# A change to a kernel

A Trainium2 kernel in Tile. Each change is traced through the code before it is run; then its result is given, and at the end why.

## The inputs

From the reference program:

~~~python
D_MODEL = 2048
BATCH = 1
SEQ = 256
DEPTH = 2
DEC_BATCH = 8
DEC_SEQ = 1
PAST_LEN = 2048
PAGE_SIZE = 128
N_MIXERS = 2
N_CONV_LAYERS = (DEPTH + 1) // N_MIXERS
N_HGRN_LAYERS = DEPTH // N_MIXERS
D_CONV = D_MODEL
CONV_WIDTH = 31
HGRN_EXPAND = 128
HGRN_HEADS = D_MODEL // HGRN_EXPAND
HGRN_DK = HGRN_EXPAND
HGRN_DV = D_MODEL // HGRN_HEADS
CHUNK = 64
D_FF = 5632
FFN_WIDTH = 3
EPS = 1e-6
kernel_name = "hybrid_conformer_hgrn2_convffn_step"
_drawn_inputs = setup_inputs
def setup_inputs(seed: int = 0) -> dict:
    key = jax.random.key(seed)
    ks = jax.random.split(key, 32)
    def nrm(k, shape, scale):
        return jax.random.normal(k, shape, dtype=jnp.float32) * scale
    D = D_MODEL
    return {
        'x_prompt': nrm(ks[0], (BATCH, SEQ, D), 1.0),
        'x_sample': nrm(ks[1], (DEC_BATCH, DEC_SEQ, D), 1.0),
        'state_conv': nrm(ks[2], (N_CONV_LAYERS, DEC_BATCH, CONV_WIDTH - 1, D_CONV), 0.5),
        'state_hgrn': nrm(ks[3], (N_HGRN_LAYERS, DEC_BATCH, HGRN_HEADS, HGRN_DK, HGRN_DV), 0.3),
        'state_ffn': nrm(ks[4], (DEPTH, DEC_BATCH, FFN_WIDTH - 1, 2 * D_FF), 1.0),
        'norm_mix': 1.0 + nrm(ks[5], (DEPTH, D), 0.02),
        'norm_ffn': 1.0 + nrm(ks[6], (DEPTH, D), 0.02),
        'norm_final': 1.0 + nrm(ks[7], (D,), 0.02),
        'conv_w_pw1': nrm(ks[8], (N_CONV_LAYERS, D, 2 * D_CONV), D ** -0.5),
        'conv_b_pw1': nrm(ks[9], (N_CONV_LAYERS, 2 * D_CONV), 0.02),
        'conv_w_dw': nrm(ks[10], (N_CONV_LAYERS, CONV_WIDTH, D_CONV), CONV_WIDTH ** -0.5),
        'conv_b_dw': nrm(ks[11], (N_CONV_LAYERS, D_CONV), 0.02),
        'conv_ln_g': 1.0 + nrm(ks[12], (N_CONV_LAYERS, D_CONV), 0.02),
        'conv_ln_b': nrm(ks[13], (N_CONV_LAYERS, D_CONV), 0.02),
        'conv_w_pw2': nrm(ks[14], (N_CONV_LAYERS, D_CONV, D), D_CONV ** -0.5),
        'conv_b_pw2': nrm(ks[15], (N_CONV_LAYERS, D), 0.02),
        'hgrn_w_q': nrm(ks[16], (N_HGRN_LAYERS, D, HGRN_HEADS * HGRN_DK), D ** -0.5),
        'hgrn_w_f': nrm(ks[17], (N_HGRN_LAYERS, D, HGRN_HEADS * HGRN_DK), D ** -0.5),
        'hgrn_w_i': nrm(ks[18], (N_HGRN_LAYERS, D, HGRN_HEADS * HGRN_DV), D ** -0.5),
        'hgrn_w_g': nrm(ks[19], (N_HGRN_LAYERS, D, D), D ** -0.5),
        'hgrn_w_o': nrm(ks[20], (N_HGRN_LAYERS, D, D), D ** -0.5),
        'hgrn_lb_raw': nrm(ks[21], (N_HGRN_LAYERS, HGRN_HEADS * HGRN_DK), 1.0),
        'hgrn_norm_g': 1.0 + nrm(ks[22], (N_HGRN_LAYERS, D), 0.02),
        'ffn_w_up': nrm(ks[23], (DEPTH, D, 2 * D_FF), D ** -0.5),
        'ffn_w_dw': nrm(ks[24], (DEPTH, FFN_WIDTH, 2 * D_FF), FFN_WIDTH ** -0.5),
        'ffn_b_dw': nrm(ks[25], (DEPTH, 2 * D_FF), 0.02),
        'ffn_w_down': nrm(ks[26], (DEPTH, D_FF, D), D_FF ** -0.5),
    }
def setup_inputs(seed=0):
    import zlib
    import numpy as np
    out = dict(_drawn_inputs(seed))
    spreads = {}
    factors = {'norm_final': 7.904,
     'conv_ln_g': 3.535,
     'conv_ln_b': 3.67,
     'hgrn_norm_g': 22.235,
     'ffn_b_dw': 2.981,
     'norm_ffn': 2.761,
     'conv_b_pw2': 4.614}
    for name, (base, spread) in spreads.items():
        noise = np.random.default_rng([zlib.crc32(name.encode()), seed]).standard_normal(out[name].shape)
        drawn = base * np.exp(spread * noise) if base else spread * noise
        out[name] = __import__('jax').numpy.asarray(drawn.astype(out[name].dtype))
    for name, factor in factors.items():
        out[name] = (out[name] * factor).astype(out[name].dtype)
    return out
~~~

## The kernel

This version passes the check below. Parts that the changes do not touch are left out, as marked.

~~~python
from contextlib import ExitStack
from itertools import zip_longest
import concourse.bass as bass
import concourse.tile as tile
from concourse import mybir
from concourse._compat import with_exitstack
F32 = mybir.dt.float32
F32R = mybir.dt.float32r
I32 = mybir.dt.int32
AF = mybir.ActivationFunctionType
ALU = mybir.AluOpType
AX = mybir.AxisListType
PSUM = bass.MemoryType.PSUM
DRAM = bass.MemoryType.DRAM
P = 128
D = 2048
KT = D // P
SEQ = 256
NB = 8
T = SEQ + NB
CW = 31
HEADS = 16
DFF = 5632
FT = DFF // P
CHUNKS = 4
FC = FT // CHUNKS
EPS = 1e-6
LV = [0, 1, 2, 4, 8, 16, 32]
_FIELDS = [
# ... lines 30 to 33 left out
COL, NPAR = {}, 0
for _n, _w in _FIELDS:
    COL[_n] = NPAR
    NPAR += _w
SPLIT = {KT + i for i in range(5, KT)} | {6, 8, 10, 12}
NATIVE = {("pw1", n) for n in range(2 * KT) if n not in SPLIT} | {("pw2", 0), ("pw2", 1), ("ho", 0)}
AHEAD = 2
LOADS = 4
TAPS, TAPS_NEXT, TAPS_LAST = (8, 18, CW), (12, 24, CW), (7, 13, 19)
FAR_PE = TAPS_LAST[2]
B = 32
NL = len(LV) - 1
GATE_AFTER = (3, 4, 6, 7, 9, 10, 12, 13, 15)
HGRN, _g = [], 0
for _h in range(HEADS):
    HGRN += [("hf", _h), ("hq", _h), ("hi", _h)]
    if _h in GATE_AFTER:
        HGRN.append(("hg", _g))
        _g += 1
HGRN += [("hg", _h) for _h in range(_g, HEADS)]
@with_exitstack
def kernel_body(ctx: ExitStack, tc: tile.TileContext, a: dict):
    nc = tc.nc
    vec, act, pe, pool = nc.vector, nc.scalar, nc.tensor, nc.gpsimd
    ctx.enter_context(tc.manual_schedule(engines={mybir.EngineType.PE, mybir.EngineType.Activation, mybir.EngineType.DVE, mybir.EngineType.Pool}))
    cp = ctx.enter_context(tc.tile_pool(name="cp", bufs=1))
    sp = ctx.enter_context(tc.tile_pool(name="sp", bufs=1))
    wp = ctx.enter_context(tc.tile_pool(name="wp", bufs=3))
    ps = None
    def bank(name):
        return ps.tile([P, 512], F32, tag="pt", name=name)
    def stat_bank(name):
        return bank(name) if conv else ps.tile([P, 512], F32, tag="st", name=name, bufs=1)
    xall = cp.tile([P, KT, T], F32, tag="x", name="x")
    x = [xall[:, k, :] for k in range(KT)]
    par = cp.tile([P, NPAR], F32, tag="par", name="par")
    cst = cp.tile([P, P + len(LV) * 64], F32, tag="cst", name="cst")
    ones = cp.tile([P, P], F32, tag="ones", name="ones")
    vec.memset(ones, 1.0)
    near = COL["w_dw"]
    nc.sync.dma_start(par[:, :near], a["par"][:, :near])
    ident = cst[:, :P]
    def pcol(name, i):
        c = COL[name] + i
        return par[:, c : c + 1]
    order = []
    for i in range(KT):
        order += [("pw1", KT + i), ("pw1", i)]
    order += [("pw2", i) for i in range(KT)]
    def ffn_order(layer):
        ups = [[(f"up{layer}", j) for f in range(c * FC, c * FC + FC) for j in (f, FT + f)] for c in range(CHUNKS)]
        dns = [[(f"dn{layer}", c * KT + n) for n in range(KT)] for c in range(CHUNKS)]
        seq = ups[0]
        for c in range(1, CHUNKS):
            seq = seq + ups[c] + dns[c - 1]
        return seq + dns[-1]
# ... lines 90 to 93 left out
    raw, parts = {}, {}
    cnt = dict(load=0, hi=0, lo=0, use=0)
    def depth(key):
        return FC if key[0].startswith("dn") else KT
    def load(between=None):
        if cnt["load"] < len(order):
            key = order[cnt["load"]]
            w = wp.tile([P, KT, P], F32, tag="w", name=f"w_{key[0]}_{key[1]}")
            src = a[key[0]][key[1]].rearrange("p (k m) -> p k m", m=P)
            if between is None:
                nc.sync.dma_start(w[:, : depth(key), :], src)
            else:
                for k in range(0, KT, 4):
                    between(k)
                    nc.sync.dma_start(w[:, k : k + 4, :], src[:, k : k + 4, :])
            raw[key] = w
            cnt["load"] += 1
    def split_hi():
        if cnt["hi"] < len(order):
            key = order[cnt["hi"]]
            cnt["hi"] += 1
            if key in NATIVE:
                parts[key] = (raw.pop(key), None)
                return
            kk = depth(key)
            wh = wp.tile([P, KT, P], F32R, tag="wh", name=f"wh_{key[0]}_{key[1]}")
            act.copy(wh[:, :kk, :], raw[key][:, :kk, :])
            parts[key] = (wh, None)
    def split_lo():
        if cnt["lo"] < len(order):
            key = order[cnt["lo"]]
            cnt["lo"] += 1
            if key in NATIVE:
                return
            kk = depth(key)
            wl = wp.tile([P, KT, P], F32R, tag="wl", name=f"wl_{key[0]}_{key[1]}")
            wh = parts[key][0]
            vec.tensor_tensor(out=wl[:, :kk, :], in0=raw.pop(key)[:, :kk, :], in1=wh.bitcast(F32)[:, :kk, :], op=ALU.subtract)
            parts[key] = (wh, wl)
    def upto(what, fn, i):
        while cnt[what] < min(i, len(order)):
            fn()
    todo = [([], [], []) for _ in range(12)]
    def later(slots, fn, last=False, first=False):
        todo[slots][0 if first else 2 if last else 1].append(fn)
    def turn():
        todo.append(([], [], []))
        return todo.pop(0)
    def flush():
        for _ in range(len(todo)):
            for fns in turn():
                for fn in fns:
                    fn()
    def step(pt, ww, k, last, rhs, full):
        wh, wl = ww
        if wl is None:
            pe.matmul(pt[:, :T], wh[:, k, :], full[k], start=(k == 0), stop=last)
            return
        rh, rl = rhs[k]
        pe.matmul(pt[:, :T], wh[:, k, :], rh, start=(k == 0), stop=False)
        pe.matmul(pt[:, :T], wh[:, k, :], rl, start=False, stop=False)
        pe.matmul(pt[:, :T], wl[:, k, :], rh, start=False, stop=last)
    def slot(keys, rhs, full=None, ahead=AHEAD):
        upto("hi", split_hi, cnt["use"] + len(keys))
        upto("lo", split_lo, cnt["use"] + len(keys))
        pts = []
        for key in keys:
            assert order[cnt["use"]] == key, (order[cnt["use"]], key)
            cnt["use"] += 1
            pts.append((bank(f"p_{key[0]}_{key[1]}"), parts.pop(key)))
        upto("load", load, cnt["use"] - 1 + LOADS)
        for k in range(depth(keys[0])):
            for pt, ww in pts:
                step(pt, ww, k, k == depth(keys[0]) - 1, rhs, full)
        begin, early, late = turn()
        for fn in begin:
            fn()
        upto("hi", split_hi, cnt["use"] + ahead)
        for fn in early:
            fn()
        upto("lo", split_lo, cnt["use"] + ahead)
        for fn in late:
            fn()
        return [pt for pt, _ in pts]
    def rsqrt_steps(y, v, t):
        yi = y.bitcast(I32)
        yield vec.tensor_scalar(out=yi, in0=v.bitcast(I32), scalar1=1, scalar2=None, op0=ALU.arith_shift_right)
        yield vec.tensor_scalar(out=yi, in0=yi, scalar1=-1.0, scalar2=float(0x5F3759DF), op0=ALU.mult, op1=ALU.add)
        for _ in range(3):
            yield vec.tensor_tensor(out=t, in0=v, in1=y, op=ALU.mult)
            yield vec.scalar_tensor_tensor(out=t, in0=t, scalar=-0.5, in1=y, op0=ALU.mult, op1=ALU.mult)
            yield vec.scalar_tensor_tensor(out=y, in0=t, scalar=1.5, in1=y, op0=ALU.add, op1=ALU.mult)
    def rsqrt(y, v, t):
        for _ in rsqrt_steps(y, v, t):
            pass
    class Stats:
        def __init__(self, name, apart=False):
            self.name, self.n, self.apart = name, 0, apart
            self.y = sp.tile([P, T], F32, tag="rstd", name=f"rstd_{name}", bufs=2)
        def square(self, src):
            sq = sp.tile([P, T], F32, tag="sq", name=f"sq_{self.name}_{self.n}", bufs=3)
            act.activation(sq, src, AF.Square)
            return sq
        def add(self, sq):
            self.last = sq
            if self.n == KT - 1 and self.apart:
                return
            if self.n == 0:
                self.acc = sp.tile([P, T], F32, tag="acc", name=f"acc_{self.name}")
                self.first = sq
            else:
                vec.tensor_tensor(out=self.acc, in0=self.first if self.n == 1 else self.acc, in1=sq, op=ALU.add)
            self.n += 1
        def finish(self, pt=None):
            if pt is None:
                pt = stat_bank(f"st_{self.name}")
                pe.matmul(pt[:, :T], ones, self.acc, start=True, stop=True)
            v = sp.tile([P, T], F32, tag="nv", name=f"nv_{self.name}")
            t = sp.tile([P, T], F32, tag="nt", name=f"nt_{self.name}")
            vec.tensor_scalar(out=v, in0=pt[:, :T], scalar1=1.0 / D, scalar2=EPS, op0=ALU.mult, op1=ALU.add)
            rsqrt(self.y, v, t)
    def high(k, src, name, scale=None, h=None):
        if h is None:
            h = sp.tile([P, T], F32R, tag=f"h{k}", name=f"h_{name}_{k}")
        if scale is None:
            act.copy(h, src)
        else:
            act.activation(h, src, AF.Identity, scale=scale)
        return h
    def low(k, src, h, name, scale=None, lo=None):
        if lo is None:
            lo = sp.tile([P, T], F32R, tag=f"l{k}", name=f"l_{name}_{k}")
        if scale is None:
            vec.tensor_tensor(out=lo, in0=src, in1=h.bitcast(F32), op=ALU.subtract)
        else:
            vec.scalar_tensor_tensor(out=lo, in0=src, scalar=scale, in1=h.bitcast(F32), op0=ALU.mult, op1=ALU.subtract)
        return h, lo
    def residual(n, pt, st, hl, name, scale, bias=None):
        hold = {}
        def add():
            if bias is None:
                vec.tensor_tensor(out=x[n], in0=x[n], in1=pt[:, :T], op=ALU.add)
            else:
                vec.scalar_tensor_tensor(out=x[n], in0=pt[:, :T], scalar=bias, in1=x[n], op0=ALU.add, op1=ALU.add)
            if st is not None:
                hold["sq"] = st.square(x[n])
            if hl is not None:
                hl.append(high(n, x[n], name, scale(n)))
            elif st is not None:
                act.activation(x[n], x[n], AF.Identity, scale=pcol("norm_final", n))
        def rest():
            if hl is not None:
                hl[n] = low(n, x[n], hl[n], name, scale(n))
            if st is not None:
                st.add(hold["sq"])
        later(0, add)
        later(0, rest, last=True)
    lb = cp.tile([P, KT], F32, tag="lb", name="lb")
    lbc = cp.tile([P, KT], F32, tag="lbc", name="lbc")
    def lower_bounds():
        r = par[:, COL["lb_raw"] : COL["lb_raw"] + KT].unsqueeze(2)
        e = cp.tile([P, KT, 1], F32, tag="e", name="e")
        vec.tensor_reduce(out=lb, in_=r, axis=AX.X, op=ALU.max)
        vec.tensor_tensor(out=e, in0=r, in1=lb.unsqueeze(2), op=ALU.subtract)
        act.activation(e, e, AF.Exp)
        vec.tensor_reduce(out=lb, in_=e, axis=AX.X, op=ALU.add)
        vec.reciprocal(lb, lb)
        vec.tensor_tensor(out=e, in0=e, in1=lb.unsqueeze(2), op=ALU.mult)
        vec.tensor_tensor(out=lb, in0=e[:, :, 0], in1=e[:, :, 0], op=ALU.subtract)
        vec.tensor_scalar(out=lbc, in0=lb, scalar1=-1.0, scalar2=1.0, op0=ALU.mult, op1=ALU.add)
    with ExitStack() as ph:
        gp = ph.enter_context(tc.tile_pool(name="gp", bufs=1))
        ps = ph.enter_context(tc.tile_pool(name="ps_conv", bufs=3, space=PSUM))
        conv = True
        cstate = gp.tile([P, KT, CW - 1, NB], F32, tag="cstate", name="cstate")
        lower_bounds()
        load(lambda k: nc.sync.dma_start(xall[:, k : k + 4, :], a["x"][:, k : k + 4, :]))
        upto("load", load, 2)
        nc.sync.dma_start(par[:, near:], a["par"][:, near:])
        upto("load", load, 3)
        nc.sync.dma_start(cstate, a["cs"])
        st = Stats("mix0")
        xr = []
        for k in range(KT):
            sq = st.square(x[k])
            t = sp.tile([P, T], F32, tag=f"h{k}", name=f"xr{k}")
            vec.tensor_scalar(out=t, in0=x[k], scalar1=pcol("norm_mix", k), scalar2=None, op0=ALU.mult)
            st.add(sq)
            xr.append(t)
        csum = gp.tile([P, KT, NB], F32, tag="csum", name="csum")
        ulast = gp.tile([P, KT, CW - 1 + NB], F32, tag="ulast", name="ulast")
        wall = par[:, COL["w_dw"] : COL["w_dw"] + KT * CW].rearrange("p (k j) -> p k j", j=CW)
        def conv_state():
            vec.tensor_tensor(out=cstate, in0=cstate, in1=wall[:, :, : CW - 1].unsqueeze(3).to_broadcast((P, KT, CW - 1, NB)),
                              op=ALU.mult)
            vec.tensor_reduce(out=csum, in_=cstate.rearrange("p k j b -> p k b j"), axis=AX.X, op=ALU.add)
        NM = 3
        c, m = [], {}
        def square(i):
            sq = m["sq", i] = sp.tile([P, T], F32, tag="sq", name=f"sq_ln_{i}", bufs=3)
            act.activation(sq, c[i], AF.Square)
        def summed(i):
            sq = m.pop(("sq", i))
            if i == 0:
                both = ps.tile([P, 2, SEQ], F32, tag="dq", name="dq", bufs=1)
                for r, z in enumerate("dq"):
                    m[z] = both[:, r, :], gp.tile([P, NB], F32, tag=z + "sum", name=z + "sum")
                    pool.memset(m[z][1], 0.0)
            for z, t in zip("dq", (c[i], sq)):
                own, tail = m[z]
                if i == 0:
                    vec.tensor_copy(own, t[:, :SEQ])
                else:
                    vec.tensor_tensor(out=own, in0=own, in1=t[:, :SEQ], op=ALU.add)
                pool.tensor_tensor(out=tail, in0=tail, in1=t[:, SEQ:], op=ALU.add)
        def sigmoid(i, pg):
            sg = m["sg", i] = gp.tile([P, T], F32, tag="sg", name=f"sg{i}", bufs=2)
            if i == 0:
                vec.tensor_tensor(out=sg, in0=pg[:, :T], in1=st.y, op=ALU.mult)
                pg = sg
            act.activation(sg, pg[:, :T], AF.Sigmoid, bias=pcol("b_pw1", KT + i))
        def glu(i, pa):
            sg = m.pop(("sg", i))
            u = gp.tile([P, T], F32, tag="u", name=f"u{i}", bufs=3)
            if i == 0:
                vec.tensor_tensor(out=u, in0=pa[:, :T], in1=st.y, op=ALU.mult)
                pa = u
            vec.scalar_tensor_tensor(out=u, in0=pa[:, :T], scalar=pcol("b_pw1", i), in1=sg, op0=ALU.add, op1=ALU.mult)
            m[i] = u
        def weight(i, d):
            return pcol("w_dw", i * CW + CW - 1 - d)
        def tap(i, dst, d, first):
            vec.scalar_tensor_tensor(out=dst[:, d - first : SEQ - first], in0=m[i][:, : SEQ - d], scalar=weight(i, d),
                                     in1=dst[:, d - first : SEQ - first], op0=ALU.mult, op1=ALU.add)
        def begin_sums(i):
            u, last = m[i], i == KT - 1
            odd_from, top, end = TAPS_LAST if last else TAPS_NEXT if i == KT - 2 else TAPS
            even = m["even", i] = ps.tile([P, 512], F32, tag="even", name=f"even{i}", bufs=2)[:, :T]
            odd = m["odd", i] = ps.tile([P, 512], F32, tag="odd", name=f"odd{i}", bufs=2)[:, odd_from:SEQ]
            act.activation(even, u, AF.Identity, scale=weight(i, 0), bias=pcol("b_dw", i))
            act.activation(odd, u[:, : SEQ - odd_from], AF.Identity, scale=weight(i, odd_from))
            ci = gp.tile([P, T], F32, tag=f"c{i}", name=f"c{i}")
            c.append(ci)
            m["products", i] = list(range(top, end))
            near = [d for d in range(1, odd_from)], [d for d in range(odd_from + 1, top)]
            m["taps", i] = [t for pair in zip_longest(*near) for t in ((even, pair[0], 0), (odd, pair[1], odd_from)) if t[1]]
        def open_far(i):
            far = m["far", i] = gp.tile([P, SEQ], F32, tag="far", name=f"far{i}", bufs=2)
            if i < NM:
                pool.memset(far, 0.0)
            else:
                act.mul(far, m["m0"][:, :SEQ], -1.0)
        def keep_last(i):
            act.copy(ulast[:, i, :], m[i][:, SEQ - CW + 1 :])
        def products(i, n):
            for d in m["products", i][:n]:
                z = gp.tile([P, SEQ - TAPS_LAST[1]], F32, tag="z", name=f"z{i}_{d}", bufs=6)[:, : SEQ - d]
                act.activation(z, m[i][:, : SEQ - d], AF.Identity, scale=weight(i, d))
                far = m["far", i][:, d:]
                pool.tensor_tensor(out=far, in0=far, in1=z, op=ALU.add)
            m["products", i] = m["products", i][n:]
        def taps(i, n):
            for t in m["taps", i][:n]:
                tap(i, *t)
            m["taps", i] = m["taps", i][n:]
        def end_sums(i):
            assert not m.pop(("taps", i)) and not m.pop(("products", i))
            even, odd, far = m.pop(("even", i)), m.pop(("odd", i)), m.pop(("far", i))
            near = SEQ - odd.shape[-1]
            vec.tensor_tensor(out=c[i][:, :SEQ], in0=even[:, :SEQ], in1=far, op=ALU.add)
            vec.tensor_tensor(out=c[i][:, SEQ:], in0=even[:, SEQ:], in1=csum[:, i, :], op=ALU.add)
            vec.tensor_tensor(out=c[i][:, near:SEQ], in0=odd, in1=c[i][:, near:SEQ], op=ALU.add)
            if i == KT - 1:
                vec.tensor_tensor(out=c[i][:, FAR_PE:SEQ], in0=m["pt"][:, FAR_PE:SEQ], in1=c[i][:, FAR_PE:SEQ], op=ALU.add)
        diag = {}
        def diagonals():
            free = gp.tile([P, CW - FAR_PE, P], F32, tag="cstate", name="diag")
            for d in range(FAR_PE, CW):
                diag[d] = free[:, d - FAR_PE, :]
                act.activation(diag[d], ident, AF.Identity, scale=weight(KT - 1, d))
        def diagonal_taps():
            u = m[KT - 1]
            pt = m["pt"] = bank("p_taps")
            for d in range(FAR_PE, CW):
                pe.matmul(pt[:, d:SEQ], diag[d], u[:, : SEQ - d], start=(d == FAR_PE), stop=(d == CW - 1))
        def centre():
            pm = bank("pm0")
            pe.matmul(pm[:, :T], ones, c[0], start=True, stop=True)
            m["m0"] = gp.tile([P, T], F32, tag="m0", name="m0")
            act.mul(m["m0"], pm[:, :T], 1.0 / P)
            later_tiles = csum[:, NM:, :]
            vec.tensor_tensor(out=later_tiles, in0=later_tiles, in1=m["m0"][:, SEQ:].unsqueeze(1).to_broadcast((P, KT - NM, NB)), op=ALU.subtract)
        def catch_up(j):
            vec.tensor_tensor(out=c[j], in0=c[j], in1=m["m0"], op=ALU.subtract)
            square(j)
        def collected():
            for z in "dq":
                own = gp.tile([P, T], F32, tag=z + "all", name=z + "all")
                act.copy(own[:, :SEQ], m[z][0])
                act.copy(own[:, SEQ:], m[z][1])
                m[z] = own
        xg = []
        def normalise():
            st.finish()
            for k in range(KT):
                g = gp.tile([P, T], F32, tag=f"xg{k}", name=f"xg{k}")
                vec.tensor_tensor(out=g, in0=xr[k], in1=st.y, op=ALU.mult)
                xg.append(g)
        xhl = []
        def high_parts(half):
            xhl.extend(high(k, xg[k], "xg") for k in range(half * KT // 2, (half + 1) * KT // 2))
        def low_parts(half):
            for k in range(half * KT // 2, (half + 1) * KT // 2):
                xhl[k] = low(k, xg[k], xhl[k], "xg")
        later(0, normalise, last=True)
        later(2, conv_state, last=True)
        for half in range(2):
            later(5 + half, lambda half=half: high_parts(half), last=True)
            later(7 + half, lambda half=half: low_parts(half), last=True)
        for i in range(KT):
            first = i == 0
            if i == 1:
                nc.sync.dma_start(cst, a["cst"])
                nc.sync.dma_start(a["o_conv_old"], a["cs"][:, :, 1:, :])
            pg, = slot([("pw1", KT + i)], xhl, xr if first else xg)
            later(0, lambda i=i, pg=pg: sigmoid(i, pg), first=True)
            pa, = slot([("pw1", i)], xhl, xr if first else xg, ahead=AHEAD if i < KT - 1 else 0)
            later(0, lambda i=i, pa=pa: (glu(i, pa), begin_sums(i)), first=True)
            if i >= NM + 2:
                later(0, lambda i=i: summed(i - 1 if i == KT - 1 else i - 2), first=True)
            if i == KT - 1:
                later(0, diagonal_taps)
                later(0, lambda i=i: (products(i, CW), taps(i, CW), collected(), keep_last(i), end_sums(i), square(i)), last=True)
                continue
            if i < NM:
# ... lines 429 to 431 left out
            later(0, lambda i=i: (products(i, 7), taps(i, 8)))
            later(1, lambda i=i: (products(i, CW if i == KT - 2 else 4), keep_last(i), taps(i, CW)))
            if i > 0:
                later(1, lambda i=i: end_sums(i - 1))
            if i > NM:
                later(1, lambda i=i: square(i - 1), last=True)
            if i == KT - 2:
                later(1, lambda i=i: (end_sums(i), square(i), summed(i - 1)), last=True)
            if i == NM - 1:
                later(1, centre, last=True)
# ... lines 442 to 449 left out
        flush()
        nc.sync.dma_start(a["o_conv_new"], ulast)
        upto("load", load, cnt["use"] + 3)
        mu = gp.tile([P, T], F32, tag="m0", name="mu")
        var = sp.tile([P, T], F32, tag="nv", name="var")
        tmp = sp.tile([P, T], F32, tag="nt", name="tmp")
        rl = sp.tile([P, T], F32, tag="rstd", name="rstd_ln", bufs=2)
        p1 = bank("p_mu")
        p2 = bank("p_var")
        for pt, own, last in (p1, m["d"], c[-1]), (p2, m["q"], m["sq", KT - 1]):
            pe.matmul(pt[:, :T], ones, own, start=True, stop=False)
            pe.matmul(pt[:, :T], ones, last, start=False, stop=True)
        act.activation(tmp, p1[:, :T], AF.Square, scale=1.0 / D)
        act.mul(mu, p1[:, :T], 1.0 / D)
        vec.scalar_tensor_tensor(out=var, in0=p2[:, :T], scalar=1.0 / D, in1=tmp, op0=ALU.mult, op1=ALU.subtract)
        vec.tensor_scalar(out=var, in0=var, scalar1=EPS, scalar2=None, op0=ALU.add)
        upto("hi", split_hi, cnt["use"] + 3)
        halves = [tuple(z[:, lo : lo + T // 2] for z in (rl, var, tmp)) for lo in (0, T // 2)]
        for _ in zip(*[rsqrt_steps(*z) for z in halves]):
            pass
        hl = []
        lows = gp.tile([P, KT, T], F32R, tag="cstate", name="lows")
        for i in range(KT):
            vec.tensor_tensor(out=c[i], in0=c[i], in1=mu, op=ALU.subtract)
            vec.tensor_tensor(out=c[i], in0=c[i], in1=rl, op=ALU.mult)
            act.activation(c[i], c[i], AF.Silu, scale=pcol("ln_g", i), bias=pcol("ln_b", i))
            hl.append(high(i, c[i], "ln", h=gp.tile([P, T], F32R, tag=f"xg{i}", name=f"h_ln_{i}")))
            if i == KT // 2:
                upto("lo", split_lo, cnt["use"] + 3)
        def lowers():
            for i in range(KT):
                hl[i] = low(i, c[i], hl[i], "ln", lo=lows[:, i, :])
        later(0, lowers)
        st = Stats("ffn0")
        nxt = []
        for g in [[0, 1]] + [[n] for n in range(2, KT)]:
            pts = slot([("pw2", n) for n in g], hl, c)
            for n, pt in zip(g, pts):
                residual(n, pt, st, nxt, "ffn0", lambda k: pcol("norm_ffn", k), pcol("b_pw2", n))
        flush()
        hl = nxt
    ps = ctx.enter_context(tc.tile_pool(name="ps", bufs=6, space=PSUM))
    conv = False
    def conv_ffn(layer, hl, rs, scale):
        rstd = rs.y
        with ExitStack() as ph:
            fp = ph.enter_context(tc.tile_pool(name="fp", bufs=2))
            f1 = ph.enter_context(tc.tile_pool(name="f1", bufs=1))
            old = [f1.tile([P, 2 * FT, NB], F32, tag=f"old{r}", name=f"old{layer}_{r}") for r in range(2)]
            pre = f1.tile([P, 2 * FT, NB], F32, tag="pre", name=f"pre{layer}")
            new = f1.tile([P, 2 * FT, 2 + NB], F32, tag="new", name=f"new{layer}")
            wv = par[:, COL["ffn_w"] + layer * 2 * FT * 3 : COL["ffn_w"] + (layer + 1) * 2 * FT * 3].rearrange(
                "p (j r) -> p j r", r=3)
            for r in range(2):
                nc.sync.dma_start(old[r], a["fs"][layer, r])
            nc.sync.dma_start(a["o_ffn_old"][layer], old[1])
            def state():
                vec.tensor_tensor(out=pre, in0=old[0], in1=wv[:, :, 0:1].to_broadcast((P, 2 * FT, NB)), op=ALU.mult)
                vec.tensor_tensor(out=old[0], in0=old[1], in1=wv[:, :, 1:2].to_broadcast((P, 2 * FT, NB)), op=ALU.mult)
                vec.tensor_tensor(out=pre, in0=pre, in1=old[0], op=ALU.add)
            later(0, rs.finish, last=True)
            later(0, state, last=True)
            def half(j, which):
                pt, = slot([(f"up{layer}", j)], hl)
                h = fp.tile([P, T], F32, tag="h" + which, name=f"H{layer}_{j}")
                cc = fp.tile([P, T], F32, tag="c" + which, name=f"C{layer}_{j}")
                def evac():
                    vec.tensor_tensor(out=h, in0=pt[:, :T], in1=rstd, op=ALU.mult)
                    act.activation(cc, h, AF.Identity, scale=wv[:, j, 2:3], bias=pcol("ffn_b", layer * 2 * FT + j))
                    act.copy(new[:, j, :], h[:, SEQ - 2 :])
                def conv():
                    for d in (1, 2):
                        vec.scalar_tensor_tensor(out=cc[:, d:SEQ], in0=h[:, : SEQ - d], scalar=wv[:, j, 2 - d : 3 - d],
                                                 in1=cc[:, d:SEQ], op0=ALU.mult, op1=ALU.add)
                    vec.tensor_tensor(out=cc[:, SEQ:], in0=cc[:, SEQ:], in1=pre[:, j, :], op=ALU.add)
# ... lines 525 to 527 left out
            def up(f):
                gh = fp.tile([P, T], F32R, tag="gh", name=f"gh{layer}_{f}", bufs=2 * FC)
                gl = fp.tile([P, T], F32R, tag="gl", name=f"gl{layer}_{f}", bufs=2 * FC)
                cg = half(f, "g")
                later(1, lambda: act.activation(cg, cg, AF.Silu))
                cu = half(FT + f, "u")
                def gate():
                    vec.tensor_tensor(out=cu, in0=cg, in1=cu, op=ALU.mult)
                    act.copy(gh, cu)
                later(1, gate)
                later(1, lambda: vec.tensor_tensor(out=gl, in0=cu, in1=gh.bitcast(F32), op=ALU.subtract), last=True)
                return gh, gl
            st = Stats(f"after{layer}", apart=scale is None)
            nxt = None if scale is None else []
            def down(ch, g):
                end = ch == CHUNKS - 1
                for n in range(KT):
                    pt, = slot([(f"dn{layer}", ch * KT + n)], g)
                    residual(n, pt, st if end else None, nxt if end else None, f"after{layer}", scale)
# ... lines 547 to 557 left out
    hl, st = conv_ffn(0, hl, st, lambda k: pcol("norm_mix", KT + k))
    with ExitStack() as ph:
        hp = ph.enter_context(tc.tile_pool(name="hp", bufs=2))
        h1 = ph.enter_context(tc.tile_pool(name="h1", bufs=1))
        dp = ph.enter_context(tc.tile_pool(name="dp", bufs=2, space=DRAM))
        rstd = st.y
        later(0, st.finish, last=True)
# ... lines 565 to 568 left out
        AT = [h1.tile([P, 2, P], F32, tag=f"AT{i}", name=f"AT{i}") for i in range(2)]
        for t in AT:
            vec.memset(t, 0.0)
        gss = h1.tile([P, HEADS, NB], F32, tag="gss", name="gss")
        NG = P // 32
        alone = []
        def windows():
            for tag in ("acc", "nv"):
                z = sp.tile([P, T], F32, tag=tag, name=f"alone_{tag}")
                vec.memset(z, 0.0)
                alone.append(z)
            m["pos"] = ps.tile([P, 512], F32, tag="st", name="pos", bufs=1)
        o2 = h1.tile([P, HEADS, T], F32, tag="o2", name="o2")
        G = {}
        for i in range(8):
            g = G[1 << i] = h1.tile([P, 2, P >> i, 2], F32, tag=f"G{1 << i}", name=f"G{1 << i}")
            vec.memset(g, 1.0)
        def gated_by(b):
            at = G[b][:, 0, 0, 1:]
            n = SEQ // (2 * b)
            return bass.AP(at.tensor, at.offset, [at.ap[0], [2, n], [2 * n - 1, 2]])
        heads = [dict() for _ in range(HEADS)]
        def normal(pt, tag, name):
            z = hp.tile([P, T], F32, tag=tag, name=name)
            vec.tensor_tensor(out=z, in0=pt[:, :T], in1=rstd, op=ALU.mult)
            return z
        def forget(h, pt):
            d = heads[h]
            d["sm"] = hp.tile([P, NB, P], F32, tag="sm", name=f"sm{h}")
            nc.sync.dma_start(d["sm"], a["hs"][h].rearrange("p (b v) -> p b v", b=NB))
            z = normal(pt, "z", f"zf{h}")
            d["qk"] = hp.tile([P, 3, T], F32, tag="qk", name=f"qk{h}")
            k = d["qk"][:, 2, :]
            fs = d["fs"] = hp.tile([P, NB], F32, tag="fs", name=f"fs{h}")
# ... lines 603 to 608 left out
        def query(h, pt):
            d = heads[h]
            z = d["zq"] = normal(pt, "z", f"zq{h}")
            act.activation(d["qk"][:, 0, :], z, AF.Sigmoid)
        def doubling(h, lo, hi):
# ... lines 614 to 621 left out
            R = d["R"]
            b = lo
            while b < hi:
                n = SEQ // (2 * b)
                g = G[b]
                if 2 * b < SEQ:
                    vec.tensor_tensor(out=gated_by(2 * b), in0=g[:, 0, :, 1].rearrange("p (n s) -> p n s", s=2),
                                      in1=g[:, 1, :, 0].rearrange("p (n s) -> p n s", s=2), op=ALU.mult)
                    R[2 * b] = h1.tile([P, 2, T], F32, tag=f"R{2 * b}", name=f"R{2 * b}_{h}")
# ... lines 631 to 633 left out
                else:
                    K = d["K"] = h1.tile([P, P], F32, tag="K", name=f"K_{h}")
                    vec.tensor_scalar(out=K, in0=R[b][:, 1, :b], scalar1=g[:, 1, 0, 0:1], scalar2=None, op0=ALU.mult)
                b *= 2
        def value(h, pt):
            d = heads[h]
            v = d["v"] = hp.tile([P, T], F32, tag="v", name=f"v{h}")
            act.copy(v, pt[:, :T])
        def flip(h):
            d = heads[h]
            v = d["v"]
            pv = d["pv"] = bank(f"pv{h}")
            for i in range(2):
                pe.transpose(pv[:, i * P : (i + 1) * P], v[:, i * P : (i + 1) * P], ident)
            pe.transpose(pv[:NB, 2 * P : 3 * P], v[:, SEQ:], ident)
        rtok = h1.tile([P, 3], F32, tag="rtok", name="rtok")
        def turned():
            pr = bank("p_rtok")
            for i in range(2):
                pe.transpose(pr[:, i * P : (i + 1) * P], rstd[:, i * P : (i + 1) * P], ident)
            pe.transpose(pr[:NB, 2 * P : 3 * P], rstd[:, SEQ:], ident)
            act.copy(rtok[:, :2], pr[:, : 2 * P].rearrange("p (i t) -> p i t", i=2)[:, :, 0])
            act.copy(rtok[:NB, 2:3], pr[:NB, 2 * P : 2 * P + 1])
        def rows(h):
            d = heads[h]
            pv = d.pop("pv")
            vs = hp.tile([NB, P], F32, tag="vs", name=f"vs{h}", bufs=1)
            act.activation(vs, pv[:NB, 2 * P : 3 * P], AF.Identity, scale=rtok[:NB, 2:3])
            V = d["V"] = hp.tile([P, 2, P], F32, tag="V", name=f"V{h}", bufs=1)
            for i in range(2):
                act.activation(V[:, i, :], pv[:, i * P : (i + 1) * P], AF.Identity, scale=rtok[:, i : i + 1])
            vd = dp.tile([NB, P], F32, tag="vd", name=f"vd{h}")
            nc.sync.dma_start(vd, vs)
            vb = d["vb"] = hp.tile([P, NB, P], F32, tag="vb", name=f"vb{h}", bufs=1)
            nc.sync.dma_start(vb, vd.rearrange("b v -> (b v)").partition_broadcast(P).rearrange("p (b v) -> p b v", b=NB))
        def scores(h):
            d = heads[h]
            R, qk, K = d["R"], d["qk"], d["K"]
            pl = d["pl"] = ps.tile([P, 2, NL, B], F32, tag="pl", name=f"pl{h}", bufs=1)
# ... lines 673 to 692 left out
        def select(h):
            d = heads[h]
            pa, pl, W = d.pop("pa"), d.pop("pl"), AT[h % 2]
            Kt = d["Kt"] = hp.tile([P, 2, P], F32, tag="Kt", name=f"Kt{h}", bufs=1)
# ... lines 697 to 699 left out
            A1 = d["A1"] = hp.tile([P, P], F32, tag="A1", name=f"A1_{h}", bufs=1)
# ... lines 701 to 704 left out
            wd = heads[h]["wd"] = hp.tile([P, 2, B], F32, tag="wd", name=f"wd{h}", bufs=1)
            vec.tensor_reduce(out=wd, in_=pl.rearrange("p o l t -> p o t l"), axis=AX.X, op=ALU.add)
        def place(h):
            for r in range(0, P, B):
                act.copy(AT[h % 2][r : r + B, :, r : r + B], heads[h]["wd"][r : r + B])
        def decay(h):
            d = heads[h]
            fs, sm = d["fs"], d["sm"]
            d["ks"] = hp.tile([P, NB], F32, tag="ks", name=f"ks{h}")
            act.copy(d["ks"], d["qk"][:, 2, SEQ:])
            act.copy(alone[h % 2][:, HEADS - 1 : 32 * NB : 32], d["qk"][:, 0, SEQ:])
            for b in range(NB):
                act.activation(sm[:, b, :], sm[:, b, :], AF.Identity, scale=fs[:, b : b + 1])
        def sample_state(h):
            d = heads[h]
            k, sm, vb = d["ks"], d["sm"], d["vb"]
            for b in range(NB):
                yield vec.scalar_tensor_tensor(out=sm[:, b, :], in0=vb[:, b, :], scalar=k[:, b : b + 1], in1=sm[:, b, :],
                                               op0=ALU.mult, op1=ALU.add)
            nc.sync.dma_start(a["o_hs"][h].rearrange("p (b v) -> p b v", b=NB), sm)
        def outputs(h):
            d = heads[h]
            Kt, V, A1, W = d["Kt"], d["V"], d["A1"], AT[h % 2]
            po = d["po"] = bank(f"po{h}")
            pe.matmul(po[:, 2 * P : 3 * P], Kt[:, 0, :], V[:, 0, :], start=True, stop=False)
            pe.matmul(po[:, 2 * P : 3 * P], Kt[:, 1, :], V[:, 1, :], start=False, stop=True)
            pe.matmul(po[:, P : 2 * P], A1, V[:, 0, :], start=True, stop=False)
            pe.matmul(po[:, P : 2 * P], W[:, 1, :], V[:, 1, :], start=False, stop=True)
            pe.matmul(po[:, :P], W[:, 0, :], V[:, 0, :], start=True, stop=True)
        def sample_outputs(h):
            sm, z, pos = heads[h]["sm"], alone[h % 2], m["pos"]
            for j in range(NB // NG):
                for g in range(NG):
                    b = NG * j + g
                    w = HEADS - 1 + 32 * b - (HEADS * j + h)
                    pe.matmul(pos[32 * g : 32 * g + 32, :P], z[:, w : w + 32], sm[:, b, :],
                              start=(h == j == 0), stop=(h == HEADS - 1 and j == NB // NG - 1))
        def squares(h):
            d = heads[h]
            po = d["po"]
            junk = hp.tile([P, P], F32, tag="junk", name=f"junk{h}", bufs=1)
            ss = d["ss"] = hp.tile([P, 2], F32, tag="ss", name=f"ss{h}")
            for i in range(2):
                act.activation(junk, po[:, i * P : (i + 1) * P], AF.Square, accum_out=ss[:, i : i + 1])
            So = hp.tile([P, P], F32, tag="So", name=f"So{h}")
            act.copy(So, po[:, 2 * P : 3 * P])
            nc.sync.dma_start(a["o_hp"][h], So)
        def head_norm(h):
            d = heads[h]
            ss = d["ss"]
            tt = hp.tile([P, 2], F32, tag="tt", name=f"tt{h}")
            d["rr"] = hp.tile([P, 2], F32, tag="rr", name=f"rr{h}")
            vec.tensor_scalar(out=ss, in0=ss, scalar1=1.0 / P, scalar2=EPS, op0=ALU.mult, op1=ALU.add)
            yield from rsqrt_steps(d["rr"], ss, tt)
        def sample_state_and_norm(h):
            for _ in zip_longest(sample_state(h), head_norm(h)):
                pass
        def normed(h):
            d = heads[h]
            po, rr = d.pop("po"), d["rr"]
            on = d["on"] = hp.tile([P, 2, P], F32, tag="on", name=f"on{h}", bufs=1)
            for i in range(2):
                act.activation(on[:, i, :], po[:, i * P : (i + 1) * P], AF.Identity, scale=rr[:, i : i + 1])
        def flop(h):
            d = heads[h]
            on = d["on"]
            pt = d["pot"] = bank(f"pot{h}")
            for i in range(2):
                pe.transpose(pt[:, i * P : (i + 1) * P], on[:, i, :], ident)
        def columns(h):
            act.copy(o2[:, h, :SEQ], heads[h].pop("pot")[:, :SEQ])
            heads[h]["done"] = True
        def gates(h, pt):
            z = heads[h]["zg"] = normal(pt, "z", f"zg{h}")
            s = heads[h]["gs"] = hp.tile([P, T], F32, tag="gsig", name=f"gsig{h}", bufs=2)
            act.activation(s, z, AF.Sigmoid)
        def gated(h):
            assert heads[h]["done"]
            z, s = heads[h]["zg"], heads[h]["gs"]
            vec.scalar_tensor_tensor(out=s, in0=z, scalar=pcol("hgrn_g", h), in1=s, op0=ALU.mult, op1=ALU.mult)
            heads[h]["gated"] = True
            vec.tensor_copy(gss[:, h, :], s[:, SEQ:])
            vec.tensor_tensor(out=o2[:, h, :SEQ], in0=o2[:, h, :SEQ], in1=s[:, :SEQ], op=ALU.mult)
        def sample_rows():
            m["rows"] = hp.tile([P, P], F32, tag="on", name="sample_rows", bufs=1)
            act.copy(m["rows"], m["pos"][:, :P])
        def sample_columns():
            m["pc"] = bank("p_sc")
            pe.transpose(m["pc"][:, :P], m["rows"], ident)
        def sample_squares():
            m["sq"] = hp.tile([P, P], F32, tag="ssq", name="sample_sq", bufs=1)
            act.activation(m["sq"], m["pc"][:, :P], AF.Square)
        def sample_sum():
            m["ps"] = bank("p_so")
            pe.matmul(m["ps"][:, :P], ones, m["sq"], start=True, stop=True)
        def sample_norm():
            two = hp.tile([P, 2, P], F32, tag="V", name="sample_two", bufs=1)
            r, v = two[:, 0, :], two[:, 1, :]
            vec.tensor_scalar(out=v, in0=m["ps"][:, :P], scalar1=1.0 / P, scalar2=EPS, op0=ALU.mult, op1=ALU.add)
            rsqrt(r, v, m["sq"])
            turn = lambda t: t.rearrange("p (g j h) -> p g j h", g=NG, h=HEADS)
            vec.tensor_tensor(out=o2[:, :, SEQ:].rearrange("p h (j g) -> p g j h", g=NG), in0=turn(m["pc"][:, :P]), in1=turn(r),
                              op=ALU.mult)
        ohl = []
        def free_highs():
            for i in range(1, 8):
                t = h1.tile([P, 2, T], F32R, tag=f"R{1 << i}", name=f"h_o_R{i}")
                yield from (t[:, 0, :], t[:, 1, :])
            for i in range(2):
                yield hp.tile([P, T], F32R, tag="v", name=f"h_o_v{i}")
        def free_lows():
            yield h1.tile([P, T], F32R, tag="G1", name="l_o_G")
            for tag, n in ("qk", 2), ("sm", 2), ("vb", 1):
                for i in range(n):
                    t = hp.tile([P, 3, T], F32R, tag=tag, name=f"l_o_{tag}{i}", bufs=n)
                    yield from (t[:, j, :] for j in range(3))
        his, los = free_highs(), free_lows()
        def parted(last):
            lo, hi = len(ohl), last + 1
            for h in range(lo, hi):
                ohl.append(high(h, o2[:, h, :], "o", h=next(his)))
            for h in range(lo, hi):
                ohl[h] = low(h, o2[:, h, :], ohl[h], "o", lo=next(los))
        def samples_gated(lo, hi):
            assert all(heads[h]["gated"] for h in range(lo, hi))
            vec.tensor_tensor(out=o2[:, lo:hi, SEQ:], in0=o2[:, lo:hi, SEQ:], in1=gss[:, lo:hi, :], op=ALU.mult)
# ... lines 831 to 871 left out
        st = Stats("ffn1")
# ... lines 873 to 880 left out
    _, st = conv_ffn(1, hl, st, None)
    with ExitStack() as ph:
        yp = ph.enter_context(tc.tile_pool(name="yp", bufs=1))
        Q = D // 4
        y = [yp.tile([P, D], F32, tag=f"y{i}", name=f"y{i}") for i in range(2)]
        ys = yp.tile([P, KT, NB], F32, tag="ys", name="ys")
        turned = {}
        def turn_back(i, c, pt):
            turned[i, c] = pt
            for j in range(4):
                pe.transpose(pt[:, j * P : (j + 1) * P], x[4 * c + j][:, i * P : (i + 1) * P], ident)
        pt = ps.tile([P, 512], F32, tag="st", name="p_ss", bufs=1)
# ... lines 893 to 900 left out
        for i in range(2):
            turn_back(i, 1, ps.tile([P, 512], F32, tag="pl", name=f"p_y{i}_1", bufs=1))
        steps, r = [], []
        for s, w in (pt[:, 0:SEQ:P], 2), (pt[:, SEQ:T], NB):
            v, t, z = (yp.tile([P, w], F32, tag=f"{name}{w}", name=f"final_{name}{w}") for name in "vtr")
# ... lines 906 to 908 left out
        for _ in zip(*steps):
# ... lines 910 to 922 left out
_OUT_SHAPES = {
# ... lines 924 to 935 left out
    def tiles(w):
        k, n = w.shape
        return np.ascontiguousarray(w.reshape(k // P, P, n // P, P).transpose(2, 1, 0, 3)).reshape(n // P, P, k)
    def chans(v):
        v = v.reshape(-1, P)
        return v.T
# ... lines 942 to 947 left out
    m["pw1"] = tiles(g["conv_w_pw1"][0])
# ... lines 949 to 987 left out
    return tuple(np.ascontiguousarray(o) for o in out)
def kernel(**inputs):
    import concourse.bacc as _bacc
    from concourse.bass_utils import run_bass_kernel_spmd as _run
    nc = _bacc.Bacc("TRN2", target_bir_lowering=False, num_devices=1)
    arrays = {f"in_{n}": v for n, v in _layout(inputs).items()}
    aps = {n[3:]: nc.dram_tensor(n, v.shape, mybir.dt.from_np(v.dtype), kind="ExternalInput").ap() for n, v in arrays.items()}
    for n, shape in _OUT_SHAPES.items():
        aps[n] = nc.dram_tensor(n, shape, F32, kind="ExternalOutput").ap()
    with tile.TileContext(nc) as tc:
        kernel_body(tc, aps)
    r = _run(nc, [arrays], core_ids=[0])
    return _unpack(r.results[0])
~~~

## The check

Each version is built for the chip and then run in the instruction-level simulator with its race detector on. The run must end, and the outputs must be finite and agree with the reference within bounds. A version can fail by a data race, a semaphore race, a deadlock, NaN or inf, wrong values, a read of memory that it has not written, or a refusal by the build. The simulator fills memory that was never written with NaN and refuses most reads of bytes that still belong to an earlier tile. Tile gives a tile its slot at its first write; tiles of one tag take their slots in the order in which the code first writes them, while other ready work may be reordered; a deadlock over slots is found when the kernel is built.

## Change 1, to the kernel above

~~~diff
--- before.py
+++ after.py
@@ -37,6 +37,8 @@
     NPAR += _w
 SPLIT = {KT + i for i in range(5, KT)} | {6, 8, 10, 12}
 NATIVE = {("pw1", n) for n in range(2 * KT) if n not in SPLIT} | {("pw2", 0), ("pw2", 1), ("ho", 0)}
+FIRST = ((0, 2), (2, 4), (4, 8), (8, 12), (12, 16))
+WAKE = 10
 AHEAD = 2
 LOADS = 4
 TAPS, TAPS_NEXT, TAPS_LAST = (8, 18, CW), (12, 24, CW), (7, 13, 19)
@@ -103,9 +105,9 @@
             if between is None:
                 nc.sync.dma_start(w[:, : depth(key), :], src)
             else:
-                for k in range(0, KT, 4):
-                    between(k)
-                    nc.sync.dma_start(w[:, k : k + 4, :], src[:, k : k + 4, :])
+                for k, e in FIRST:
+                    between(k, e)
+                    nc.sync.dma_start(w[:, k:e, :], src[:, k:e, :])
             raw[key] = w
             cnt["load"] += 1
     def split_hi():
@@ -153,7 +155,7 @@
         pe.matmul(pt[:, :T], wh[:, k, :], rh, start=(k == 0), stop=False)
         pe.matmul(pt[:, :T], wh[:, k, :], rl, start=False, stop=False)
         pe.matmul(pt[:, :T], wl[:, k, :], rh, start=False, stop=last)
-    def slot(keys, rhs, full=None, ahead=AHEAD):
+    def slot(keys, rhs, full=None, ahead=AHEAD, amid=None):
         upto("hi", split_hi, cnt["use"] + len(keys))
         upto("lo", split_lo, cnt["use"] + len(keys))
         pts = []
@@ -163,6 +165,8 @@
             pts.append((bank(f"p_{key[0]}_{key[1]}"), parts.pop(key)))
         upto("load", load, cnt["use"] - 1 + LOADS)
         for k in range(depth(keys[0])):
+            if amid is not None and k == KT // 4:
+                amid()
             for pt, ww in pts:
                 step(pt, ww, k, k == depth(keys[0]) - 1, rhs, full)
         begin, early, late = turn()
@@ -183,6 +187,9 @@
             yield vec.tensor_tensor(out=t, in0=v, in1=y, op=ALU.mult)
             yield vec.scalar_tensor_tensor(out=t, in0=t, scalar=-0.5, in1=y, op0=ALU.mult, op1=ALU.mult)
             yield vec.scalar_tensor_tensor(out=y, in0=t, scalar=1.5, in1=y, op0=ALU.add, op1=ALU.mult)
+    def in_halves(y, v, t):
+        for _ in zip(*[rsqrt_steps(*(z[:, lo : lo + T // 2] for z in (y, v, t))) for lo in (0, T // 2)]):
+            pass
     def rsqrt(y, v, t):
         for _ in rsqrt_steps(y, v, t):
             pass
@@ -266,20 +273,29 @@
         ps = ph.enter_context(tc.tile_pool(name="ps_conv", bufs=3, space=PSUM))
         conv = True
         cstate = gp.tile([P, KT, CW - 1, NB], F32, tag="cstate", name="cstate")
+        idle = ps.tile([P, 2, SEQ], F32, tag="dq", name="idle", bufs=1)
+        for _ in range(WAKE):
+            pe.matmul(idle[:, 0, :P], ones, ones, start=True, stop=True)
         lower_bounds()
-        load(lambda k: nc.sync.dma_start(xall[:, k : k + 4, :], a["x"][:, k : k + 4, :]))
+        load(lambda k, e: nc.sync.dma_start(xall[:, k:e, :], a["x"][:, k:e, :]))
         upto("load", load, 2)
         nc.sync.dma_start(par[:, near:], a["par"][:, near:])
         upto("load", load, 3)
         nc.sync.dma_start(cstate, a["cs"])
         st = Stats("mix0")
         xr = []
+        acc = [sp.tile([P, T], F32, tag=tag, name=f"acc_mix{r}") for r, tag in enumerate(("acc", "nt"))]
+        sqs = []
         for k in range(KT):
-            sq = st.square(x[k])
+            sq = gp.tile([P, T], F32, tag=f"c{k}", name=f"sq_mix_{k}")
+            act.activation(sq, x[k], AF.Square)
+            sqs.append(sq)
             t = sp.tile([P, T], F32, tag=f"h{k}", name=f"xr{k}")
             vec.tensor_scalar(out=t, in0=x[k], scalar1=pcol("norm_mix", k), scalar2=None, op0=ALU.mult)
-            st.add(sq)
             xr.append(t)
+            if k > 1:
+                r = k % 2
+                (vec, pool)[r].tensor_tensor(out=acc[r], in0=sqs[r] if k < 4 else acc[r], in1=sq, op=ALU.add)
         csum = gp.tile([P, KT, NB], F32, tag="csum", name="csum")
         ulast = gp.tile([P, KT, CW - 1 + NB], F32, tag="ulast", name="ulast")
         wall = par[:, COL["w_dw"] : COL["w_dw"] + KT * CW].rearrange("p (k j) -> p k j", j=CW)
@@ -393,8 +409,15 @@
                 act.copy(own[:, SEQ:], m[z][1])
                 m[z] = own
         xg = []
+        def summed_squares():
+            m["st"] = stat_bank("st_mix")
+            for r in range(2):
+                pe.matmul(m["st"][:, :T], ones, acc[r], start=r == 0, stop=r == 1)
         def normalise():
-            st.finish()
+            v = sp.tile([P, T], F32, tag="nv", name="nv_mix")
+            t = sp.tile([P, T], F32, tag="nt", name="nt_mix")
+            vec.tensor_scalar(out=v, in0=m["st"][:, :T], scalar1=1.0 / D, scalar2=EPS, op0=ALU.mult, op1=ALU.add)
+            in_halves(st.y, v, t)
             for k in range(KT):
                 g = gp.tile([P, T], F32, tag=f"xg{k}", name=f"xg{k}")
                 vec.tensor_tensor(out=g, in0=xr[k], in1=st.y, op=ALU.mult)
@@ -405,7 +428,7 @@
         def low_parts(half):
             for k in range(half * KT // 2, (half + 1) * KT // 2):
                 xhl[k] = low(k, xg[k], xhl[k], "xg")
-        later(0, normalise, last=True)
+        later(1, normalise, last=True)
         later(2, conv_state, last=True)
         for half in range(2):
             later(5 + half, lambda half=half: high_parts(half), last=True)
@@ -417,7 +440,7 @@
                 nc.sync.dma_start(a["o_conv_old"], a["cs"][:, :, 1:, :])
             pg, = slot([("pw1", KT + i)], xhl, xr if first else xg)
             later(0, lambda i=i, pg=pg: sigmoid(i, pg), first=True)
-            pa, = slot([("pw1", i)], xhl, xr if first else xg, ahead=AHEAD if i < KT - 1 else 0)
+            pa, = slot([("pw1", i)], xhl, xr if first else xg, ahead=AHEAD if i < KT - 1 else 0, amid=summed_squares if first else None)
             later(0, lambda i=i, pa=pa: (glu(i, pa), begin_sums(i)), first=True)
             if i >= NM + 2:
                 later(0, lambda i=i: summed(i - 1 if i == KT - 1 else i - 2), first=True)
@@ -464,9 +487,7 @@
         vec.scalar_tensor_tensor(out=var, in0=p2[:, :T], scalar=1.0 / D, in1=tmp, op0=ALU.mult, op1=ALU.subtract)
         vec.tensor_scalar(out=var, in0=var, scalar1=EPS, scalar2=None, op0=ALU.add)
         upto("hi", split_hi, cnt["use"] + 3)
-        halves = [tuple(z[:, lo : lo + T // 2] for z in (rl, var, tmp)) for lo in (0, T // 2)]
-        for _ in zip(*[rsqrt_steps(*z) for z in halves]):
-            pass
+        in_halves(rl, var, tmp)
         hl = []
         lows = gp.tile([P, KT, T], F32R, tag="cstate", name="lows")
         for i in range(KT):
~~~

### Trace

1. Hunks in order.
- Constants: `FIRST` (five k ranges) and `WAKE = 10`.
- `load`: the first weight tile (tag `w`) is filled in pieces `k:e`, with `between(k, e)` in front of each.
- `slot`: new argument `amid`, called at `k == KT // 4`, which is k = 4, in front of that trip's matmuls.
- `in_halves`: two interleaved `rsqrt_steps` over columns 0:132 and 132:264.
- Conv phase start: tile `idle` (PSUM tag `dq`) gets ten matmuls of `ones`. The `x` lambda takes `(k, e)`. The squares go to gp tags `c0`..`c15`. Two accumulators use sp tags `acc` and `nt`, one added up on DVE and one on Pool.
- `summed_squares`: a bank of tag `pt` and two matmuls.
- `normalise`: reads `m["st"]`, writes tiles of tags `nv` and `nt`, then `st.y`.
- Scheduling: `normalise` moves from `later(0, ..., last=True)` to `later(1, ..., last=True)`.
- Second slot of i = 0: `amid=summed_squares`.
- Layer norm: its inline halves are replaced by `in_halves(rl, var, tmp)`.

2. Does `FIRST` cover the tile? The ranges (0,2), (2,4), (4,8), (8,12), (12,16) meet end to end and finish at KT = 16. Both the lambda and the weight copy use the same `k:e`. All 16 blocks of `xall` and of the first `w` tile are written once, and nothing overlaps.

3. Wake-up matmuls. `vec.memset(ones, 1.0)` stands earlier, so `ones` has a writer. `idle[:, 0, :P]` is 128 fp32 columns, inside one 2 KiB bank, and each matmul has `start=True`. The tile is [P, 2, 256] fp32, 2048 bytes, the same as `both`, which later uses tag `dq` with `bufs=1`. PSUM tags are `pt` 3, `even` 2, `odd` 2, `dq` 1: eight banks. `idle` has no reader. `both` is first written by `vec.tensor_copy(own, t[:, :SEQ])` in `summed(0)`, and all ten PE writes precede it in dependency terms, since Tile tracks the slot's earlier accessors. Bits left set by these matmuls matter only to a later matmul, and `both` is written by DVE.

4. The squares. For k = 0 and 1, `sqs` gets tiles and nothing is added. For k = 2, r = 0: `acc[0] = sqs[0] + sqs[2]` on DVE. For k = 3, r = 1: `acc[1] = sqs[1] + sqs[3]` on Pool. For k = 4, `acc[0] += sqs[4]`. For k = 15, `acc[1] += sqs[15]`. Each of the sixteen squares is counted once. Pool touches only SBUF here, so the ban on PSUM for GpSimd is not met. Pool adding to its own accumulator stays on the same partitions per core.

5. Tag reuse of the squares. `ci` of tag `c0` is first written in `end_sums(0)`, queued behind the slots of i = 1. By then the last reader of `sqs[0]`, the k = 2 add, is already issued. For `c15` the distance is larger. No cycle forms, since none of these adds waits on anything from `begin_sums`.

6. Does tag `nt` hold two live tiles? `acc[1]` sits in the single slot of `nt`, and `nt_mix` wants the same slot. The last reader of `acc[1]` is the second matmul of `summed_squares`. The first write of `nt_mix` comes in `in_halves`, after the read of `m["st"]`, which needs that matmul. The order is a chain forward, so the slot frees.

7. Banks of tag `pt`. First writes run `p_pw1_16` (slot call 1), `p_pw1_0` (slot call 2, k = 0), then `st_mix` (call 2, in front of k = 4): three tiles for three slots. The fourth, `p_pw1_17`, belongs to slot call 3 and needs `p_pw1_16` released by `sigmoid(0)`, whose instruction belongs to the turn of call 2. The `start=r == 0, stop=r == 1` pair is in a bank of its own, so its first matmul does not clear bits of the open group in `p_pw1_0`.

8. Which turn runs `normalise`? `later(n, fn)` appends to `todo[n]`, and `turn()` pops `todo[0]` once per slot call, after that call's matmuls.
- Before the loop: `todo[1]` holds `normalise` in list 2 (late). `todo[0]` holds none of the new work.
- Call 1, `slot([("pw1", KT + 0)], ...)`: matmuls into `pg`, then `turn()` pops the old `todo[0]`. `normalise` does not run. The old `todo[1]` is now `todo[0]`.
- `later(0, ... sigmoid(i, pg), first=True)`: `sigmoid(0)` enters list 0 (begin) of that same entry.
- Call 2, `slot([("pw1", 0)], ..., amid=summed_squares)`: k = 0..3, then `m["st"]` is written, then k = 4..15. `turn()` pops the entry with `sigmoid(0)` in `begin` and `normalise` in `late`.

9. Inside call 2 the code runs `for fn in begin: fn()` first, then the splits and `early`, then `for fn in late: fn()`. So `sigmoid(0)` is issued in front of `normalise`. What does it read? `if i == 0: vec.tensor_tensor(out=sg, in0=pg[:, :T], in1=st.y, op=ALU.mult)`. It reads `st.y`, all 264 columns.

10. Who has written `st.y` by then? `Stats.__init__` only creates it: `self.y = sp.tile([P, T], F32, tag="rstd", ...)`. The old writer ran through `st.finish()` in call 1's late list, one whole call ahead of `sigmoid(0)`. The new writer is `in_halves(st.y, v, t)` in `normalise`, whose first write is the shift into `y.bitcast(I32)`. Nothing between the constructor and call 2's begin list names `st.y`: the squares loop writes `acc`, `c{k}` and `h{k}`, and `summed_squares` writes `m["st"]`.

11. Could scheduling put the writer first? `manual_schedule` lists DVE, and both the read and the writes are DVE instructions traced read first. A dependency tracker that goes by trace order makes the later write wait on the earlier read. No edge makes the read wait. The name `rstd` has `bufs=2`, and this is its first tile, so no earlier data lies there either; the tile has no slot from a first write at that read.

12. Could an unseen line rescue it? The left-out lines of the loop follow `if i < NM:` and lie after call 2 of i = 0, too late for this read. The other left-out lines belong to `order`, later phases and the host side.

13. Other readers. `glu(0)` reads `st.y` in call 3's begin, after call 2's late list, so it has its writer. `xg` is filled in `normalise` at the end of call 2 and first used by call 3 as `full`, so the list is populated. Call 2 itself uses `xr`. `conv_state` at turn 2 and the high parts at turns 5 and 6 still come after.

14. Layer norm: `in_halves(rl, var, tmp)` slices each at 0:132 and 132:264, as the removed lines did, and leaves the arithmetic alone.

15. Weighing. The accumulators, banks and wake-up matmuls are in order. One fault stands on every schedule: `sigmoid(0)` reads `st.y` before its only writer is issued. If the read were let through, NaN fill would reach `sg`, but the unwritten read itself comes first. The forecast is a refused or reported read of never-written memory at `in1=st.y`.

Verdict before the run: it reads memory that it has not written, or goes out of bounds (chance of passing: 3 in 100).

### Result

The version read memory that it had not written, or went out of bounds.

~~~text
RuntimeError: Attempt to read data for sbuf tensor rstd_mix0_118 (id: 17) accessed memory that's uninitialized
~~~

## Trying a fix

Steps 9 and 10 found this fault. The message's `rstd_mix0_118` is `st.y`, which `sigmoid(0)` reads in call 2's begin list while `normalise`, its only writer, waits in the late list. The repair must put `normalise` after `summed_squares` yet before `sigmoid(0)`.

~~~diff
--- before.py
+++ after.py
@@ -429,5 +429,5 @@
             for k in range(half * KT // 2, (half + 1) * KT // 2):
                 xhl[k] = low(k, xg[k], xhl[k], "xg")
-        later(1, normalise, last=True)
+        later(1, normalise, first=True)
         later(2, conv_state, last=True)
         for half in range(2):
~~~

`normalise` is registered before the loop, so it heads the begin list that `sigmoid(0)` joins after call 1. It still follows `summed_squares`, and `glu(0)` and `xg` come later. The third `pt` bank is free for `st_mix`, and `p_pw1_17` likely waits only on `sigmoid(0)`, which depends on nothing in call 3. What remains is a hidden fault in the shared slots of `nt`, `dq` or `c0` to `c15`, which the first read masked; none shows in the code. Chance of passing: 90 in 100.

The patched version passed the check.

The run confirms that `normalise` at the head of call 2's begin list writes `st.y` in time; the patched version was not run on a chip. The patch cures the fault and gives up nothing of the change. The forecast says `p_pw1_17` "waits only on `sigmoid(0)`"; that does not hold: its first matmul reads `xg[0]`, which `normalise` writes. `FIRST` and the layer norm's `in_halves` were not run alone.

## Why change 1 failed

The rule is the order in `slot`: `begin` runs before `late`, and within one list the callback queued first runs first. Before the change, `later(0, normalise, last=True)` wrote `st.y` in call 1's late list, one call ahead of `sigmoid(0)`.

A chip would be harmed too (not run): the first gate would multiply by bytes that are not this normaliser's, so `sg` and then `u` of tile 0 would be wrong.

The trace in hindsight. Steps 8 to 10 decided it, and their call and list counts recount correctly. Step 12 says "The other left-out lines belong to `order`, later phases and the host side", yet lines 30 to 33 are left out inside `_FIELDS = [`; this does not bear on the result. Step 11 argued that the tile has no slot at that read; the result shows that the build let the read through and the simulator refused it by name. No second fault was named. The patched version settles that `idle`, the `nt` reuse and the third `pt` bank pass in the simulator.

To carry over. When a producer callback is moved to a later turn of a deferred-work queue, list what runs between its old place and its new one, which takes in the slots' own matmuls, the callbacks of the turns between and those that run earlier in the same turn, and check that none of it reads what the producer writes.
